# A change to a kernel

A Trainium2 kernel in raw Bass. Each change is traced through the code before it is run; then its result is given, and at the end why.

## The inputs

From the reference program:

~~~python
D_MODEL = 1024
BATCH = 1
SEQ = 256
DEPTH = 1
PLE_DIM = 256
EPS = 1e-6
RET_HEADS = 4
RET_DK = 128
RET_DV = 128
RET_CHUNK = 128
SWA_HEADS = 8
SWA_KV_HEADS = 2
SWA_GROUP = SWA_HEADS // SWA_KV_HEADS
SWA_HD = 64
WINDOW = 128
N_GROUPS = 4
EXPERTS_PER_GROUP = 8
N_EXPERTS = N_GROUPS * EXPERTS_PER_GROUP
EXPERT_FF = 256
TOP_K = 2
RET_QK = RET_HEADS * RET_DK
RET_V = RET_HEADS * RET_DV
SWA_Q = SWA_HEADS * SWA_HD
SWA_KV = SWA_KV_HEADS * SWA_HD
IN_SPLITS = (RET_QK, RET_QK, RET_V, RET_V, SWA_Q, SWA_KV, SWA_KV, D_MODEL, D_MODEL)
IN_WIDTH = sum(IN_SPLITS)
DEPTH_2 = 2
CTX_LEN = 256
GRID_W = 64
N_BRANCHES = 3
NA_HEADS = 8
NA_HEAD_DIM = 64
NA_WIDTH = NA_HEADS * NA_HEAD_DIM
NA_WIN_H = 8
NA_WIN_W = 16
GM_GROUPS = 4
GM_CHUNK = 128
GM_GROUP_DIM = 128
GM_WIDTH = GM_GROUPS * GM_GROUP_DIM
MLA_HEADS = 8
MLA_Q_RANK = 256
MLA_KV_RANK = 128
MLA_NOPE = 64
MLA_ROPE = 32
MLA_V = 64
MLA_QK = MLA_NOPE + MLA_ROPE
ROPE_AXIS_PAIRS = MLA_ROPE // 4
ROPE_THETA = 10000.0
def setup_inputs(seed=0):
    out = dict(first_inputs(seed))
    for name, value in second_inputs(seed + 1).items():
        if name != "x":
            out[name + "_2"] = value
    return out
def setup_inputs(seed=0):
    import zlib
    import numpy as np
    out = dict(_drawn_inputs(seed))
    spreads = {}
    factors = {'ret_gn_g': 3.67,
     'q_norm_g': 4.237,
     'k_norm_g': 4.325,
     'b_router_group': 3.081,
     'b_router_expert': 2.678,
     'ple_gate_norm_g': 8.0,
     'ple_norm_g': 6.32,
     'ctx_2': 3.168,
     'g_norm1_2': 8.0,
     'g_norm2_2': 5.313,
     'na_q_gain_2': 8.0,
     'na_k_gain_2': 8.0,
     'na_rpb_2': 43.308,
     'gm_ln_g_2': 8.0,
     'gm_ln_b_2': 8.0,
     'gm_b_s_2': 8.0,
     'mla_cq_gain_2': 8.0,
     'mla_ckv_gain_2': 8.0,
     'mla_w_uq_2': 2.936,
     'mla_q_gain_2': 8.0,
     'mla_k_gain_2': 8.0,
     'attn_sinks': 8.0}
    for name, (base, spread) in spreads.items():
        noise = np.random.default_rng([zlib.crc32(name.encode()), seed]).standard_normal(out[name].shape)
        drawn = base * np.exp(spread * noise) if base else spread * noise
        out[name] = jnp.asarray(drawn.astype(out[name].dtype))
    for name, factor in factors.items():
        out[name] = (out[name] * factor).astype(out[name].dtype)
    return out
~~~

## The kernel

This version passes the check below. Parts that the changes do not touch are left out, as marked.

~~~python
from contextlib import ExitStack
import numpy as np
import concourse.bass as bass
from concourse import mybir
F32 = mybir.dt.float32
F32R = mybir.dt.float32r
ALU = mybir.AluOpType
ACT = mybir.ActivationFunctionType
AX = mybir.AxisListType
P = 128
D = 1024
KD = D // P
S = 256
ST = S // P
EPS = 1e-6
# ... lines 16 to 24 left out
MLA_H, MLA_QK, MLA_NOPE, MLA_ROPE, MLA_V = 8, 96, 64, 32, 64
# ... lines 26 to 40 left out
LC_G, LC_B, LC_WS, LC_BS, N_LC = 0, 512, 1024, 1536, 2048
# ... lines 42 to 48 left out
X_UPDATES = 7 * KD
ACC = 4
# ... lines 51 to 57 stand in the diff
FULL = 8
GROUPS_O = 16
# ... lines 60 to 66 stand in the diff
    def __init__(self):
        self.blocks = []
# ... lines 69 to 71 left out
        self.tile_at = {}
        self.freed = {}
# ... lines 74 to 84 left out
        self.tile_at[name] = len(self.tiles)
        self.tiles.append((name, reader))
        self.read[reader] += 1
        self.freed[name] = (reader, self.read[reader])
# ... lines 89 to 121 left out
        for hf in range(2):
# ... lines 123 to 151 left out
        for hf in range(2):
# ... lines 153 to 160 left out
def make_plan(t):
    plan = Plan()
    plan.tile("n_mix", "act")
# ... lines 164 to 186 left out
    plan.n_before_moe = len(plan.blocks)
# ... lines 188 to 193 left out
    for l in range(2):
        L = f"B{l}"
# ... lines 196 to 212 left out
        def raw(i):
# ... lines 214 to 237 left out
def program(nc, t, out):
    plan = make_plan(t)
    ctx = ExitStack()
    with ctx:
        def sb(name, shape, dtype=F32):
            return ctx.enter_context(nc.sbuf_tensor(name, shape, dtype))
# ... lines 244 to 248 left out
        def sem(name):
            return ctx.enter_context(nc.semaphore(name))
# ... lines 251 to 254 left out
        A, AR = views("A", [P, 16384], "AR", [P, 16384])
        BR = sb("BR", [P, 4096])
        SQ = sb("SQ", [P, 2, 512])
        SCR, CR = views("SCR", [P, BUFS * 2 * CHUNK], "CR", [P, BUFS, 2, CHUNK])
        R = sb("R", [P, 2, 512])
        TMP = sb("TMP", [P, 2, 512])
        CST = sb("CST", [P, 3, P])
        VEC = sb("VEC", [P, N_VEC])
        LC = sb("LC", [P, N_LC])
        ROPE = sb("ROPE", [P, 2 * S + 2 * MLA_QK])
# ... lines 265 to 267 left out
        JUNK = sb("JUNK", [P, D])
        IDS = sb("IDS", [P, GROUPS_O], mybir.dt.int32)
        PS = ctx.enter_context(nc.psum_tensor("PS", [P, 8, 512], F32))
# ... lines 271 to 273 left out
        KR_AT = ROPE[0:MLA_ROPE, 2 * S + MLA_QK:2 * S + 2 * MLA_QK]
# ... lines 275 to 278 left out
        def vec(name, k=0):
            at = VEC_AT[name][0] + k
            return VEC[:, at:at + 1]
# ... lines 282 to 301 left out
        SC = cut(14336, 2, D)
# ... lines 303 to 319 left out
        BELOW = RT[:, 496:496 + 32 * GROUPS_O].rearrange("p (j e) -> p j e", j=GROUPS_O)
        COUNT = RT[:, 1008:1008 + GROUPS_O]
# ... lines 322 to 327 stand in the diff
        landed = [sem(f"weights_landed{i}") for i in range(RING)]
        loaded_x = sem("loaded_x")
# ... lines 330 to 332 left out
        tile_ready = sem("tile_ready")
        freed = {"act": sem("tile_freed_by_act"), "dve": sem("tile_freed_by_dve")}
# ... lines 335 to 337 left out
        silu_c, evac = sem("silu_c"), sem("evacuated")
# ... lines 339 to 348 left out
        over_landed = [sem(f"overflow_chunk_landed{i}") for i in range(OW)]
# ... lines 350 to 362 left out
        ml_sq, ml_rstd = sem("mla_squares"), sem("mla_rstd")
        gv_stats, gv_rstd, lc_loaded, bias_loaded = (sem("gv_stats"), sem("gv_rstd"), sem("lc_loaded"),
                                                     sem("bias_loaded"))
        hid_sq = sem("hid_square")
        hid_hi, hid_ready, x_ready, gv_ready = sem("hid_high"), sem("hid_ready"), sem("x_ready"), sem("gv_ready")
# ... lines 368 to 375 stand in the diff
            T = 2 * S if l == 0 else S
            return dict(
                T=T, NQ=cut(0, 4, T), NK=cut(2048, 4, 512), NV=cut(4096, 4, 512), YN=cut(6144, 4, T),
                U=cut(8192, 4, T), GV=cut(10240, T // P, 512), CQ=cut(12288, 2, T), CKV=cut(13312, 1, 512),
                KR=A[0:MLA_ROPE, 13824:14336], YM=cut(14336, 4, T), MQ=cut(0, MLA_H, T), MV=cut(4096, 4, 512),
# ... lines 381 to 386 stand in the diff
            if T == S:
                hi = {0: 0, 1: 2048, 2: 0}[b]
# ... lines 389 to 396 left out
        def chunk_views(i):
            b, k0, kn, c0, cn = plan.chunks[i]
            _, _, kt, cols = plan.blocks[b]
# ... lines 400 to 407 left out
            return whole[:, at:at + 3 * CHUNK].rearrange("p (e n) -> p e n", e=3)
        def over_slot(n):
# ... lines 410 to 416 stand in the diff
        def wait_expert_used(eng, n):
            b, c = divmod(n, EXP_CHUNKS)
            if c == EXP_CHUNKS - 1:
                eng.wait_ge(y_ready, 2 * b + 2)
            else:
                eng.wait_ge(moe_used, (EXP_CHUNKS - 1) * b + c + 1)
        def wait_landed(eng, n):
            eng.wait_ge(moe_landed[n % NW], 16 * (n // NW + 1))
            eng.wait_ge(over_landed[n % OW], 16 * (n // OW + 1))
# ... lines 426 to 491 left out
        def _(sp):
# ... lines 493 to 495 left out
            def wait_used(n):
                kind, count = plan.block_end[plan.blocks[n][0]]
                sp.wait_ge(tile_ready if kind == "tile" else lo_done, count)
# ... lines 499 to 506 left out
            for dst, src in ((BR[:, 0:t["mask1"].shape[1]], t["mask1"]), (SM[0:1, 256:256 + 36], t["b_r"]),
# ... lines 508 to 510 left out
                sp.dma_start(dst, src).then_inc(loaded_in, 16)
# ... lines 512 to 514 left out
            def load_expert_chunk(n):
# ... lines 516 to 519 left out
                elif n < NW:
                    sp.wait_ge(tile_ready, after_router)
# ... lines 522 to 541 left out
            sp.wait_ge(stored, 16 * KD // 2)
        @block.gpsimd
# ... lines 544 to 550 stand in the diff
            def load_overflow(n, j, dst, landed_at):
                gp.indirect_dma_start(
                    out=dst, out_offset=None, in_=rows_of,
                    in_offset=bass.IndirectOffsetOnAxis(ap=IDS[:, j:j + 1], axis=0),
                    element_offset=(n % EXP_CHUNKS) * P * CHUNK,
                    bounds_check=(N_EXP - 1) * EXP_CHUNKS * P + P - 1, oob_is_err=False).then_inc(landed_at, 16)
# ... lines 557 to 562 stand in the diff
                    if n >= OW:
                        wait_expert_used(gp, n - OW)
                    load_overflow(n, r, over_slot(n), over_landed[n % OW])
# ... lines 566 to 581 stand in the diff
            gp.wait_ge(mod_used, 2 * MOD_TILES)
            gp.dma_start(BR[:, :], t["na_bias"][1]).then_inc(bias1_loaded, 16)
        @block.tensor
        def _(pe):
# ... lines 586 to 594 left out
            def open_tile(name):
                n = plan.tile_at[name]
                if n >= ACC:
                    reader, count = plan.freed[plan.tiles[n - ACC][0]]
                    pe.wait_ge(freed[reader], count)
                return PS[:, n % ACC, :]
            def weights(name):
                n = plan.block_at[name]
                _, _, kt, cols = plan.blocks[n]
                pe.wait_ge(landed[n % RING], 16 * (n // RING + 1))
                return ring[:, n % RING, 0:kt * cols].rearrange("p (k n) -> p k n", k=kt)
            def fm(W, tile, c0, M, rhs, kt, T):
# ... lines 607 to 609 left out
                mm.then_inc(tile_ready, 1)
# ... lines 611 to 620 left out
            def fm3(tile, T, x=None):
# ... lines 622 to 628 left out
                mm.then_inc(tile_ready, 1)
            def fm3_first(tiles, T):
                banks = [open_tile(tile) for tile in tiles]
                W = [split_weights() for _ in tiles]
                for k in range(KD):
                    pe.wait_ge(normed, waits.pop(0))
                    for bank, w in zip(banks, W):
                        mm = product(bank[:, 0:T], [part[:, k, :] for part in w], (HH[:, k, 0:T], HL[:, k, 0:T]),
                                     k, k == 0, k == KD - 1)
                        if k == KD - 1:
                            mm.then_inc(tile_ready, 1)
# ... lines 640 to 926 left out
            for l in range(2):
# ... lines 928 to 932 left out
                def project(name, T, n=4):
                    behind = norms_behind(l, name) if name in ("q", "cq", "u") else {}
                    for j in range(n):
                        fm3(f"{L}{name}{j}", T)
                        for norm_tile, _ in behind.get(j, []):
                            _, sq, lhs, _, _ = items[int(norm_tile[6:])]
# ... lines 939 to 944 left out
                            mm.then_inc(tile_ready, 1)
# ... lines 946 to 956 left out
                for q in range(T // P):
# ... lines 958 to 963 left out
                    mm.then_inc(tile_ready, 1)
# ... lines 965 to 968 left out
                Wq, Wk = weights(L + "uq"), weights(L + "ukv")
                def raw(i):
                    bank, hd = open_tile(f"{L}raw{i}"), i % MLA_H
                    if i < MLA_H:
                        for k in range(2):
# ... lines 974 to 983 stand in the diff
                        raw(i + 1)
                    Ti = T if i < MLA_H else 512
                    bank = open_tile(f"{L}ss{i}")
                    pe.wait_ge(ml_sq, c["ml"] + i + 1)
                    pe.matmul(bank[0:MLA_QK, 0:Ti], ONES[0:MLA_QK, 0:MLA_QK], SQ[0:MLA_QK, i % 2, 0:Ti], start=True,
                              stop=True).then_inc(tile_ready, 1)
                    bank = open_tile(f"{L}rx{i}")
                    pe.wait_ge(freed["dve"], plan.freed[f"{L}raw{i}"][1])
                    src = b["MQ"][0:MLA_QK, i, 0:S] if i < MLA_H else b["MK"][0:MLA_QK, i - MLA_H, 0:S]
                    pe.matmul(bank[0:MLA_QK, 0:S], ROT, src, start=True, stop=True).then_inc(tile_ready, 1)
                c["ml"] += 2 * MLA_H
                for j in range(4):
                    bank = open_tile(f"{L}mv{j}")
                    pe.matmul(bank, b["CKV"][:, 0, j * P:j * P + P],
                              Wk[:, 0, MLA_H * MLA_QK:MLA_H * MLA_QK + 512], start=True, stop=True
                              ).then_inc(tile_ready, 1)
# ... lines 1000 to 1025 left out
        def _(act):
# ... lines 1027 to 1037 left out
            def split(name):
                while c["chunk"] < plan.split_by[plan.tile_at[name]]:
                    i = c["chunk"]
                    c["chunk"] += 1
                    b = plan.chunks[i][0]
                    act.wait_ge(landed[b % RING], 16 * (b // RING + 1))
                    if i >= BUFS:
                        kind, count = plan.chunk_end[i - BUFS]
                        act.wait_ge(tile_ready if kind == "tile" else part_used, count)
                    src, hi, _ = chunk_views(i)
                    act.activation(hi, src, ACT.Copy).then_inc(hi_done, 1)
            def bank(name):
                split(name)
                act.wait_ge(tile_ready, plan.tile_at[name] + 1)
                return bank_of(name)
# ... lines 1053 to 1057 left out
            def ln_exp():
                act.preload_act_table_set("natural_log_exp_and_others")
            def norm_square(k, src, sq, x_tiles=None):
# ... lines 1061 to 1064 left out
                act.activation(sq(k), src(k), ACT.Square).then_inc(squares, 1)
            def norm(tile, n, src, sq, T, inv, x_tiles=None, r=0, k0=0):
# ... lines 1067 to 1069 left out
                inverse_root(tile, R[:, r, 0:T], inv, T).then_inc(rstd, 1)
# ... lines 1071 to 1081 left out
            def evacuate(name, dst, func=ACT.Copy, M=P, T=512):
                act.activation(dst, bank(name)[0:M, 0:T], func).then_inc(freed["act"], 1)
# ... lines 1084 to 1118 left out
            def merge(L, ys, Y, T):
                n = len(ys)
                def merged_high(k):
                    c["merged"] += 1
                    act.wait_ge(merged, c["merged"])
# ... lines 1124 to 1129 stand in the diff
                                if L == "A" and b == 0:
                                    act.wait_ge(ret_done, j + 1)
                                act.activation(branch_parts(b, T)[0][:, j, :], ys[b][:, j, 0:T], ACT.Copy
                                               ).then_inc(branch_hi, 1)
                            if b or hf:
                                prev = f"{L}o{b if hf else b - 1}{1 - hf}{j}"
                                act.wait_ge(freed["dve"], plan.freed[prev][1])
# ... lines 1137 to 1139 left out
                for j in range(4):
                    split(f"{L}o{n - 1}1{j}")
                    merged_high(4 + j)
            act.wait_ge(loaded_x, 48)
            norm("n_mix", KD, lambda k: X[:, k, 0:S], lambda k: NS[:, k, 0:S], S, 1.0 / D)
# ... lines 1145 to 1157 stand in the diff
                if j < 3:
                    act.activation(SQ[:, j % 2, :], qk[:, j * 512:j * 512 + 512], ACT.Square).then_inc(hn_sq, 1)
                evacuate(f"rq{j}", RQ[:, j, :], T=S)
                if j < 3:
                    if j == 2:
                        act.wait_ge(hn_done, 1)
                    inverse_root(f"hn1_{j}", R[:, 1 - j % 2, :], 1.0 / 64, 512).then_inc(hn_rstd, 1)
# ... lines 1165 to 1173 left out
            for hd in range(RET_H):
                act.activation(YR[:, hd, :], bank(f"ret_y{hd}")[:, 0:S], ACT.Copy).then_inc(freed["act"], 1)
            act.drain().then_inc(evac, 1)
            yr = YR.rearrange("p h n -> p (h n)")
            for j in range(2):
                act.wait_ge(centred, j + 1)
                act.activation(SQ[:, j, :], yr[:, j * 512:j * 512 + 512], ACT.Square).then_inc(varsq, 1)
            for j in range(2):
                inverse_root(f"ret_var{j}", R[:, j, :], 1.0 / RET_D, 512).then_inc(rstd, 1)
# ... lines 1183 to 1214 left out
            for b in range(ROUNDS):
                nxt = b // 2 + 1
                wait_expert_used(act, EXP_CHUNKS * b + 3)
                act.activation(HID[:, b % 2, :], GU[:, 0:S], ACT.Silu).then_inc(silu_done, 1)
# ... lines 1219 to 1231 left out
            act.wait_ge(freed["act"], plan.freed["ple7"][1])
            for k in range(KD):
                act.activation(PLSQ[:, k, :], PL[:, k, :], ACT.Square).then_inc(squares, 1)
            for j in range(8):
                if j == 2:
                    ln_exp()
                    inverse_root("n_ple", R[:, 1, 0:S], 1.0 / D, S).then_inc(rstd, 1)
# ... lines 1239 to 1245 left out
            for l in range(2):
# ... lines 1247 to 1252 left out
                def square_items(i):
                    for x, sq in zip(items[i][0], items[i][1]):
                        act.activation(sq, x, ACT.Square).then_inc(hn_sq, 1)
# ... lines 1256 to 1270 left out
                act.wait_ge(freed["act"], plan.freed[L + "k3"][1])
                project("q", b["NQ"], T)
                act.wait_ge(freed["act"], plan.freed[f"{L}norm3"][1])
# ... lines 1274 to 1285 left out
                act.activation(rs, rs, ACT.Exp, scale=-0.5).then_inc(gv_rstd, 1)
                act.wait_ge(freed["act"], plan.freed[L + "v3"][1])
# ... lines 1288 to 1290 left out
                attention(na_units(l))
                next_phase()
# ... lines 1293 to 1300 stand in the diff
                        square(i + 1)
                    Ti = T if i < MLA_H else 512
                    if i >= 2:
                        act.wait_ge(ml_done, c["ml"] + i - 1)
                    inverse_root(f"{L}ss{i}", R[0:MLA_QK, i % 2, 0:Ti], 1.0 / MLA_QK, Ti, MLA_QK
                                 ).then_inc(ml_rstd, 1)
                c["ml"] += 2 * MLA_H
                for j in range(4):
                    evacuate(f"{L}mv{j}", b["MV"][:, j, :])
                next_phase()
# ... lines 1311 to 1316 stand in the diff
                if l == 0:
                    act.wait_ge(c_again, 16)
                    act.activation(SC2, SC2, ACT.Silu).then_inc(silu_again, 1)
                def up(g):
                    for j in range(GT):
# ... lines 1322 to 1328 left out
                        act.wait_ge(freed["act"], plan.freed[name][1])
                        act.activation(hidden(g, j, T)[0], relu, ACT.Square).then_inc(hid_hi, 1)
# ... lines 1331 to 1341 left out
        def _(dve):
            ph = [0]
            c = dict(step=0, squares=4 * KD, rstd=0, scaled=0, hn=0, ml=0, unit=0, merged=0, merged_hi=0, branch=0, normed=0, x=0, chunk=0, nh=0,
                     mod=[0, 0])
# ... lines 1346 to 1354 left out
            def split(name):
                while c["chunk"] < plan.split_by[plan.tile_at[name]]:
                    c["chunk"] += 1
                    dve.wait_ge(hi_done, c["chunk"])
                    src, hi, lo = chunk_views(c["chunk"] - 1)
                    dve.tensor_tensor(lo, src, hi, ALU.subtract).then_inc(lo_done, 1)
            def bank(name):
                split(name)
                dve.wait_ge(tile_ready, plan.tile_at[name] + 1)
                return bank_of(name)
            def own(name):
                dve.wait_ge(freed["dve"], plan.freed[name][1])
# ... lines 1367 to 1377 left out
            def norm(n, src, dst, T, gain, r=0):
                wait_rstd()
                for k in range(n):
                    dve.scalar_tensor_tensor(out=dst(k), in0=src(k), scalar=gain(k), in1=R[:, r, 0:T],
                                             op0=ALU.mult, op1=ALU.mult).then_inc(normed, 1)
                c["normed"] += n
            def norm_split(T, gain, shift=None, where=NS):
                wait_rstd()
                parts = [(st, k) for k in range(KD) for st in range(T // S)]
                def scale(st, k):
# ... lines 1388 to 1410 left out
            def attention(units):
                u0 = c["unit"]
                c["unit"] += len(units)
                def maxima(u):
# ... lines 1415 to 1422 left out
                    dve.tensor_scalar(nm, m, x["sink"], -1.0, ALU.max, ALU.mult).then_inc(negmax, 1)
# ... lines 1424 to 1443 left out
            def merge(L, ys, Y, T):
# ... lines 1445 to 1450 left out
                for b in range(n):
                    for j in range(4):
                        split(f"{L}gate{b}0{j}")
                        c["branch"] += 1
                        dve.wait_ge(branch_hi, c["branch"])
# ... lines 1456 to 1462 stand in the diff
                            split(name)
                            dve.wait_ge(freed["act"], plan.freed[gate][1])
                            ps, y = bank(name)[:, 0:T], Y[:, hf * 4 + j, 0:T]
                            dst = y if b == 0 else TMP[:, j % 2, 0:T]
                            dve.tensor_tensor(dst, SG[:, j, 0:T], ps, ALU.mult).then_inc(freed["dve"], 1)
                            own(name)
                            if b:
                                ins = dve.tensor_tensor(y, y, TMP[:, j % 2, 0:T], ALU.add)
                                if b == n - 1:
                                    c["merged"] += 1
                                    ins.then_inc(merged, 1)
                                    dve.wait_ge(merged, c["merged"])
                                    if hf:
# ... lines 1476 to 1482 stand in the diff
            def columns(j):
                r = TMP[:, 1, j * S:j * S + S]
                return r, {n: r[:, i:i + 1] for n, i in dict(gmax=49, gw=50, best=51, m1=104, m2=105, dist=106,
                                                             ratio=107, s=108).items()}
            def route(j):
# ... lines 1488 to 1491 left out
                dve.tensor_copy(r[:, 0:36], bank(name)[:, 0:36]).then_inc(freed["dve"], 1)
# ... lines 1493 to 1528 left out
            def places():
# ... lines 1530 to 1554 left out
                dve.wait_ge(mod_step, sum(c["mod"]))
# ... lines 1556 to 1560 left out
            def overflow_ids(upto):
# ... lines 1562 to 1565 left out
                dve.tensor_scalar(IDS[:, :], COUNT, float(EXP_CHUNKS * P), LOCAL, ALU.mult, ALU.add).then_inc(ids_ready, 1)
# ... lines 1567 to 1578 left out
            def scatter_matrix(b):
# ... lines 1580 to 1590 left out
                dve.scalar_tensor_tensor(out=SCA[:, b % 2, :], in0=ROWS[:, 1, :], scalar=at, in1=TW[:, 1, :],
                                         op0=ALU.is_equal, op1=ALU.add).then_inc(scatter_ready, 1)
            steps = [[(n, st) for n in range(MOD_TILES) for st in range(2 if l == 0 or n < 2 * KD else 1)]
                     for l in range(2)]
            def modulate_next(l):
# ... lines 1596 to 1610 stand in the diff
                    dve.wait_ge(mod_step, done)
                    dve.nop().then_inc(mod_used, 1)
            def modulation_bias(l, n0, n1):
                b0 = VEC_AT["bmod"][0] + MOD_TILES * l
                for st in range(2):
                    last = n1 if l == 0 or st == 0 else min(n1, 2 * KD)
                    if n0 < last:
                        step(dve.tensor_tensor(MOD[:, l, n0:last, st], MOD[:, l, n0:last, st],
                                               VEC[:, b0 + n0:b0 + last], ALU.add))
            dve.wait_ge(loaded_x, 48)
            for name, dim in (("qn_g", SWA_D), ("naq_0", NA_D), ("naq_1", NA_D), ("mq_0", MLA_QK), ("mq_1", MLA_QK)):
                step(dve.tensor_scalar(vec(name), vec(name), dim ** -0.5, None, ALU.mult))
            split("n_mix")
            norm_split(S, lambda st, k: vec("mix_g", k))
            for j in range(4):
# ... lines 1626 to 1635 stand in the diff
                dve.wait_ge(hn_rstd, i + 1)
                x = qk[:, i * 512:i * 512 + 512]
                dve.scalar_tensor_tensor(out=x, in0=x, scalar=vec("qn_g" if i < 2 else "kn_g"), in1=R[:, 1 - i % 2, :],
                                         op0=ALU.mult, op1=ALU.mult).then_inc(hn_done, 1)
# ... lines 1640 to 1644 left out
            dve.wait_ge(loaded_in, 16 * 6)
            for hd in range(RET_H):
                name = f"ret_s{hd}"
                ps = bank(name)
                if hd >= 2:
                    dve.wait_ge(tile_ready, plan.tile_at[f"ret_y{hd - 2}"] + 1)
                dve.tensor_tensor(RSM[:, hd % 2, :], BRET[:, hd, :], ps[:, 0:384], ALU.mult).then_inc(masked, 1)
                dve.wait_ge(masked, hd + 1)
                dve.nop().then_inc(freed["dve"], 1)
            yr = YR.rearrange("p h n -> p (h n)")
            for j in range(2):
                name = f"ret_mean{j}"
                at = slice(j * 512, j * 512 + 512)
                dve.scalar_tensor_tensor(out=yr[:, at], in0=bank(name), scalar=-1.0 / RET_D, in1=yr[:, at],
                                         op0=ALU.mult, op1=ALU.add).then_inc(freed["dve"], 1)
# ... lines 1660 to 1666 left out
            for hd in range(RET_H):
# ... lines 1668 to 1670 left out
                dve.scalar_tensor_tensor(out=YR[:, hd, :], in0=YR[:, hd, :], scalar=vec("ret_b", hd),
                                         in1=RG[:, hd, :], op0=ALU.add, op1=ALU.mult).then_inc(ret_done, 1)
            YA = BR[:, 0:KD * S].rearrange("p (k n) -> p k n", k=KD)
            merge("A", [YR, YS], YA, S)
            for j in range(KD):
                name = f"Aout{j}"
                dve.tensor_tensor(X[:, j, 0:S], X[:, j, 0:S], bank(name)[:, 0:S], ALU.add).then_inc(freed["dve"], 1)
# ... lines 1678 to 1685 stand in the diff
            dve.memset(TMP[:, 0, :], 0.0)
            step(dve.memset(RT[:, 448:544], 0.0))
# ... lines 1688 to 1708 left out
            for b in range(ROUNDS):
                dve.wait_ge(silu_done, b + 1)
                dve.scalar_tensor_tensor(out=HID[:, b % 2, :], in0=HID[:, b % 2, :], scalar=WSLOT[:, b % 2:b % 2 + 1],
                                         in1=GU[:, S:2 * S], op0=ALU.mult, op1=ALU.mult).then_inc(hid_done, 1)
                if b % 2 and b // 2 + 2 < ROUNDS // 2:
                    gather_matrix(b // 2 + 2)
                y_rest(b, 0)
# ... lines 1716 to 1721 stand in the diff
            c["x"] += KD
            dve.wait_ge(x_ready, c["x"])
            split("n_pleg")
            norm_split(S, lambda st, k: vec("pleg_g", k))
            split("n_ple")
            norm(KD, lambda k: PL[:, k, :], lambda k: PL[:, k, :], S, lambda k: vec("ple_g", k), r=1)
            dve.wait_ge(normed, c["normed"])
            for j in range(KD):
                split(f"pleg{j}")
                dve.wait_ge(freed["act"], plan.freed[f"pleg{j}"][1])
                dve.tensor_tensor(TMP[:, j % 2, 0:S], SG[:, j % 4, 0:S], PL[:, j, :], ALU.mult).then_inc(gate_used, 1)
                dve.wait_ge(gate_used, j + 1)
                dve.tensor_tensor(X[:, j, 0:S], X[:, j, 0:S], TMP[:, j % 2, 0:S], ALU.add).then_inc(x_ready, 1)
# ... lines 1735 to 1740 left out
            def gains(l, n):
                g, tile = ((f"g1_{l}", 8), (f"g2_{l}", 32))[n]
                at = VEC_AT[g][0]
# ... lines 1744 to 1750 stand in the diff
            for l in range(2):
                L, b = f"B{l}", lens(l)
                T = b["T"]
                def residual(name, j, tile, last=True):
# ... lines 1755 to 1761 left out
                    ins.then_inc(freed["dve"], 1)
# ... lines 1763 to 1766 left out
                split(f"{L}n1")
                norm_modulated(512, 0, l, 0)
                items = norm_items(l)
                mv = SM[:, 40:40 + 2 * (T // P)].rearrange("p (t s) -> p t s", s=2)
                def project(name, n=4):
# ... lines 1772 to 1780 stand in the diff
                            dve.wait_ge(hn_rstd, c["hn"] + 1)
                            for x, (gain, k) in zip(items[i][0], items[i][4]):
                                w = x.shape[-1]
                                ins = dve.scalar_tensor_tensor(out=x, in0=x, scalar=vec(gain, k),
                                                               in1=R[:, 1 - i % 2, 0:w], op0=ALU.mult, op1=ALU.mult)
# ... lines 1786 to 1789 left out
                project("cq", 2)
                project("ckv", 1)
# ... lines 1792 to 1800 stand in the diff
                    if q_ < T // P - 1:
                        step(ins)
                    else:
# ... lines 1804 to 1817 stand in the diff
                    step(dve.tensor_scalar(v, v, mv[:, q_, 0:1], SM[:, 56 + q_:57 + q_], ALU.subtract, ALU.mult))
                    step(dve.tensor_tensor(v, v, LC[:, LC_G:LC_G + 512], ALU.mult))
                    ins = dve.tensor_tensor(v, v, LC[:, LC_B:LC_B + 512], ALU.add)
# ... lines 1821 to 1831 left out
                for j in range(4):
                    dve.wait_ge(freed["act"], plan.freed[f"{L}u{j}"][1])
                for q_ in range(T // P):
                    u = b["U"][:, :, q_ * P:q_ * P + P]
                    ps = bank(f"{L}mix{q_}").rearrange("p (g n) -> p g n", g=GM_G)
                    dve.tensor_tensor(u, u, ps, ALU.mult).then_inc(freed["dve"], 1)
# ... lines 1838 to 1840 left out
                def head(i):
                    return b["MQ"][0:MLA_QK, i, :] if i < MLA_H else b["MK"][0:MLA_QK, i - MLA_H, :]
                def scale(i):
# ... lines 1844 to 1852 stand in the diff
                    own(f"{L}raw{i}")
                    tmp, x = TMP[0:MLA_QK, i % 2, 0:S], head(i)
                    dve.tensor_tensor(tmp, SIN, bank(name)[0:MLA_QK, 0:S], ALU.mult).then_inc(freed["dve"], 1)
                    own(name)
                    step(dve.tensor_tensor(x[:, 0:S], x[:, 0:S], COS, ALU.mult))
# ... lines 1858 to 1863 stand in the diff
                        scale(i + 1)
                    rotate(i)
                c["ml"] += 2 * MLA_H
                next_phase()
# ... lines 1868 to 1873 stand in the diff
                        add_square(j - 1, T, NS2)
                    residual(f"{L}out{j}", j, 16)
                split(f"{L}n2")
                norm_modulated(T, 1, l, 24, NS2)
                hid0 = FFN // P * l
                def up(g):
                    def rest(j):
# ... lines 1881 to 1883 left out
                        dve.tensor_tensor(lo, SQ[:, j % 2, 0:T], hi, ALU.subtract).then_inc(hid_ready, 1)
                    for j in range(GT):
                        name = f"{L}up{g * GT + j}"
                        split(name)
                        dve.wait_ge(freed["act"], plan.freed[name][1])
# ... lines 1889 to 1891 left out
                        dve.tensor_tensor(SQ[:, j % 2, 0:T], relu, relu, ALU.mult).then_inc(hid_sq, 1)
# ... lines 1893 to 1912 left out
                if l == 0:
                    dve.wait_ge(mod_step, sum(c["mod"]))
# ... lines 1915 to 1969 left out
def layout(i):
# ... lines 1971 to 1979 left out
    vec = [np.full((P, 1), EPS, f), cols(i["mix_norm_g"][0]), cols(i["ffn_norm_g"][0]), cols(i["ple_gate_norm_g"][0]),
# ... lines 1981 to 1990 left out
    lc = np.stack([np.concatenate([rows(i["gm_ln_g_2"][l], P), rows(i["gm_ln_b_2"][l], P),
# ... lines 1992 to 1996 left out
    return dict(
# ... lines 1998 to 2007 left out
        c_rows=np.concatenate([rows(i["c_2"], P), rows(i["c_ctx_2"], P)], axis=1),
# ... lines 2009 to 2022 left out
~~~

## The check

Each version is built for the chip and then run in the instruction-level simulator with its race detector on. The run must end, and the outputs must be finite and agree with the reference within bounds. A version can fail by a data race, a semaphore race, a deadlock, NaN or inf, wrong values, a read of memory that it has not written, or a refusal by the build. The simulator fills memory that was never written with NaN and refuses most reads of bytes that still belong to an earlier tile. The race detector takes semaphore waits and drains, with what follows from them, as order. Queue order serves between TensorE's matmuls and transposes, except in the row-tile case below; on another engine it does not order a compute instruction's write after an earlier compute instruction's read, whatever the distance. It also counts as data races, when nothing orders them, two engines on one PSUM bank and 32-partition quadrant, reads included; two matmuls from different row tiles of one tiling mode into one bank and quadrant; and two Pool instructions in which different Q7 cores both read or both write the same 16 partitions, the cores being counted from each operand's start partition. A wait on an engine's compute instruction covers its earlier compute instructions. Most reads of SBUF or PSUM bytes last written under another tensor's name are refused, padding included.

## Change 1, to the kernel above

~~~diff
--- before.py
+++ after.py
@@ -51,7 +51,8 @@
 N_P = 4
 N_STAT = 6
 MOD_TILES = 6 * KD
-MOD_BEFORE = 21
+MOD_LATE = 14
+MOD_EARLY = 2 * KD
 LANE = 32
 LANES = P // LANE
 ROUNDS = 12
@@ -60,7 +61,7 @@
 ENOUGH = (S - 1) // LANE
 EXP_CHUNKS = 6
 NW = EXP_CHUNKS
-OW = 4
+OW = 3
 def experts_of(r):
     return list(range(3 * r, 3 * r + 3)) if r < FULL else list(range(FULL + 2 * r, FULL + 2 * r + 2))
 class Plan:
@@ -322,6 +323,7 @@
         MW = LC[:, :].rearrange("p (b n) -> p b n", b=2)
         MW2 = BR[:, 0:2 * D].rearrange("p (b n) -> p b n", b=2)
         SC2 = BR[:, 2 * D:4 * D].rearrange("p (s n) -> p s n", s=2)
+        SCM = [x[:, :, :].rearrange("p a n -> p (a n)") for x in (SQ, R)]
         PL = cut(0, KD, S)
         PLSQ = cut(2048, KD, S)
         loaded_in = sem("loaded_in")
@@ -368,8 +370,10 @@
         bias1_loaded = sem("bias1_loaded")
         c_again, silu_again, mod_used, mod_step = (sem("c_loaded_again"), sem("silu_c_again"), sem("w_mod_used"),
                                                    sem("mod_step"))
+        c_between, silu_between = sem("c_loaded_between"), sem("silu_c_between")
         mw_landed = [sem(f"w_mod_landed{i}") for i in range(2)]
         stored = sem("stored")
+        rope_key, rope_key_scaled = sem("rope_key_ready"), sem("rope_key_scaled")
         hn_done, gate_used, ml_done = sem("head_norm_done"), sem("gate_used"), sem("mla_done")
         router_group, router_exp, router_top = sem("router_group"), sem("router_exp"), sem("router_top")
         def lens(l):
@@ -381,6 +385,7 @@
                 MK=BR[:, :].rearrange("p (h n) -> p h n", h=MLA_H),
                 BIAS=BR[:, :].rearrange("p (t h n) -> p t h n", t=ST, h=NA_H),
                 Y=BR[:, 0:KD * T].rearrange("p (k n) -> p k n", k=KD))
+        KRB, KRG = PS[0:MLA_QK, 4, :], A[0:MLA_QK, 10240:10752]
         def part(at, n, T):
             return AR[:, at:at + n * T].rearrange("p (n w) -> p n w", n=n)
         def branch_parts(b, T):
@@ -410,7 +415,7 @@
             s = n % OW
             if s < 2:
                 return BR[:, s * CHUNK:s * CHUNK + CHUNK]
-            return JUNK[:, :] if s == 2 else TMP[:, :, :].rearrange("p a n -> p (a n)")
+            return TMP[:, :, :].rearrange("p a n -> p (a n)")
         def lane_weights(n):
             W = expert_slot(n)
             return [W[:, 0, :], W[:, 1, :], W[:, 2, :], over_slot(n)]
@@ -544,7 +549,7 @@
         def _(gp):
             def load_mod(l, n):
                 i = MOD_TILES * l + n
-                if n >= 2:
+                if n >= 2 and (l, n - 2) not in ((0, MOD_EARLY - 2), (0, MOD_EARLY - 1)):
                     gp.wait_ge(mod_used, i - 1)
                 gp.dma_start((MW, MW2)[l][:, n % 2, :], t["w_mod"][i]).then_inc(mw_landed[n % 2], 16)
             rows_of = t["w_exp"].rearrange("e c p n -> (e c p) n")
@@ -557,6 +562,9 @@
             def overflow():
                 gp.wait_ge(ids_ready, 1)
                 for n in range(EXPERT_CHUNKS):
+                    if n == 5 * EXP_CHUNKS:
+                        for m in range(MOD_LATE, MOD_EARLY):
+                            load_mod(0, m)
                     r = n // EXP_CHUNKS
                     if n == OW - 1:
                         gp.wait_ge(gathered, 4)
@@ -566,16 +574,21 @@
                     if r >= FULL:
                         wait_expert_used(gp, n - NW)
                         load_overflow(n, r + ROUNDS - FULL, expert_slot(n)[:, 2, :], more_landed[n % NW])
-            gp.wait_ge(tile_ready, plan.tile_at["n_mix"] + 1)
-            for n in range(MOD_BEFORE):
+            gp.wait_ge(tile_ready, plan.tile_at["sq3"] + 1)
+            for n in range(MOD_LATE):
                 load_mod(0, n)
             overflow()
-            for n in range(MOD_BEFORE, MOD_TILES):
+            gp.wait_ge(mod_used, MOD_EARLY)
+            gp.dma_start(LC[:, :], t["lc"][0]).then_inc(lc_loaded, 16)
+            gp.wait_ge(ml_done, 2 * MLA_H)
+            for st in range(2):
+                gp.dma_start(SCM[st], t["c_rows"][:, st * D:st * D + D]).then_inc(c_between, 16)
+            gp.wait_ge(tile_ready, plan.tile_at["B0mix3"] + 1)
+            for n in range(MOD_EARLY, MOD_TILES):
                 load_mod(0, n)
-            gp.wait_ge(mod_used, MOD_TILES)
-            gp.dma_start(LC[:, :], t["lc"][0]).then_inc(lc_loaded, 16)
             gp.wait_ge(tile_ready, plan.tile_at["B0out7"] + 1)
             gp.dma_start(BR[:, 2 * D:4 * D], t["c_rows"]).then_inc(c_again, 16)
+            gp.wait_ge(mod_used, MOD_TILES)
             gp.dma_start(LC[:, :], t["lc"][1]).then_inc(lc_loaded, 16)
             for n in range(MOD_TILES):
                 load_mod(1, n)
@@ -974,10 +987,10 @@
                             mm = pe.matmul(bank[0:MLA_QK, 0:T], Wq[:, k, hd * MLA_QK:hd * MLA_QK + MLA_QK],
                                            b["CQ"][:, k, 0:T], start=(k == 0), stop=(k == 1))
                     else:
-                        pe.matmul(bank[0:MLA_QK, :], Wk[:, 0, hd * MLA_QK:hd * MLA_QK + MLA_QK], b["CKV"][:, 0, :],
-                                  start=True, stop=False)
-                        mm = pe.matmul(bank[0:MLA_QK, :], KR_AT, b["KR"], start=False, stop=True)
+                        mm = pe.matmul(bank[0:MLA_QK, :], Wk[:, 0, hd * MLA_QK:hd * MLA_QK + MLA_QK],
+                                       b["CKV"][:, 0, :], start=True, stop=True)
                     mm.then_inc(tile_ready, 1)
+                pe.matmul(KRB, KR_AT, b["KR"], start=True, stop=True).then_inc(rope_key, 1)
                 raw(0)
                 for i in range(2 * MLA_H):
                     if i + 1 < 2 * MLA_H:
@@ -1124,6 +1137,10 @@
                     act.activation(merged_parts(k, T)[0], Y[:, k, 0:T], ACT.Copy).then_inc(merged_hi, 1)
                 for b in range(n):
                     for hf in range(2):
+                        if L == "B0" and b == 0 and hf:
+                            act.wait_ge(c_between, 32)
+                            for st in range(2):
+                                act.activation(SCM[st], SCM[st], ACT.Silu).then_inc(silu_between, 1)
                         for j in range(4):
                             split(f"{L}gate{b}{hf}{j}")
                             if hf == 0:
@@ -1145,13 +1162,13 @@
             norm_high(S)
             for j in range(4):
                 evacuate(f"sq{j}", QK[:, j, :], T=S)
-            act.wait_ge(loaded_in, 16 * 6)
-            act.activation(SC, SC, ACT.Silu).then_inc(silu_c, 1)
-            ln_exp()
             for j in range(SWA_KV):
                 evacuate(f"sk{j}", QK[:, 4 + j, :], T=S)
             for j in range(ST):
                 evacuate(f"sv{j}", SV[:, j, :], T=P)
+            act.wait_ge(loaded_in, 16 * 6)
+            act.activation(SC, SC, ACT.Silu).then_inc(silu_c, 1)
+            ln_exp()
             act.wait_ge(freed["act"], plan.freed[f"sk{SWA_KV - 1}"][1])
             qk = QK.rearrange("p j n -> p (j n)")
             for j in range(4):
@@ -1293,8 +1310,12 @@
                 ln_exp()
                 def square(i):
                     Ti = T if i < MLA_H else 512
-                    act.activation(SQ[0:MLA_QK, i % 2, 0:Ti], bank(f"{L}raw{i}")[0:MLA_QK, 0:Ti], ACT.Square
-                                   ).then_inc(ml_sq, 1)
+                    M = MLA_QK if i < MLA_H else MLA_NOPE
+                    if MLA_H <= i < MLA_H + 2:
+                        act.wait_ge(rope_key, l + 1)
+                        act.wait_ge(tile_ready, plan.tile_at[f"{L}ss{i - 2}"] + 1)
+                        act.activation(SQ[MLA_NOPE:MLA_QK, i % 2, :], KRB[MLA_NOPE:MLA_QK, :], ACT.Square)
+                    act.activation(SQ[0:M, i % 2, 0:Ti], bank(f"{L}raw{i}")[0:M, 0:Ti], ACT.Square).then_inc(ml_sq, 1)
                 square(0)
                 for i in range(2 * MLA_H):
                     if i + 1 < 2 * MLA_H:
@@ -1311,6 +1332,8 @@
                 attention(mla_units(l))
                 next_phase()
                 merge(L, [b["YN"], b["U"], b["YM"]], b["Y"], T)
+                if l == 0:
+                    act.wait_ge(mod_used, MOD_TILES)
                 norm(f"{L}n2", KD, lambda k: X[:, k, 0:T], lambda k: NS2[:, k, 0:T], T, 1.0 / D,
                      lambda k: f"{L}out{k}")
                 norm_high(T, lambda st, k: MOD[:, l, 24 + k, st:st + 1], NS2)
@@ -1456,7 +1479,15 @@
                         hi, lo = branch_parts(b, T)
                         dve.tensor_tensor(lo[:, j, :], ys[b][:, j, 0:T], hi[:, j, :], ALU.subtract
                                           ).then_inc(branch_split, 1)
+                        if L == "B0" and b:
+                            for _ in range(3):
+                                modulate_next(0)
                     for hf in range(2):
+                        if L == "B0" and hf:
+                            for j in range(4):
+                                split(f"{L}gate{b}{hf}{j}")
+                                for _ in range(3 if b else 4):
+                                    modulate_next(0)
                         for j in range(4):
                             name = f"{L}o{b}{hf}{j}"
                             gate = f"{L}gate{b}{hf}{j}"
@@ -1476,7 +1507,7 @@
                                         merged_rest(j)
                                 else:
                                     step(ins)
-                            if L == "A":
+                            if L == "A" and (j % 2 or b and not hf):
                                 modulate_next(0)
                 for j in range(4):
                     merged_rest(4 + j)
@@ -1596,15 +1627,18 @@
                 if c["mod"][l] == len(steps[l]):
                     return
                 n, st = steps[l][c["mod"][l]]
+                early = l == 0 and n < MOD_EARLY
                 c["mod"][l] += 1
                 done = sum(c["mod"])
-                if c["mod"][l] == 1:
+                if st == 0 and n == 0:
                     dve.wait_ge((silu_c, silu_again)[l], 1)
+                if l == 0 and st == 0 and n == MOD_EARLY:
+                    dve.wait_ge(silu_between, 2)
                 if done > 1:
                     dve.wait_ge(mod_step, done - 1)
                 if st == 0:
                     dve.wait_ge(mw_landed[n % 2], 16 * (MOD_TILES // 2 * l + n // 2 + 1))
-                dve.tensor_tensor_reduce(out=JUNK[:, :], in0=(MW, MW2)[l][:, n % 2, :], in1=(SC, SC2)[l][:, st, :], scale=1.0,
+                dve.tensor_tensor_reduce(out=JUNK[:, :], in0=(MW, MW2)[l][:, n % 2, :], in1=SC2[:, st, :] if l else SC[:, st, :] if early else SCM[st], scale=1.0,
                                          scalar=0.0, op0=ALU.mult, op1=ALU.add,
                                          accum_out=MOD[:, l, n, st:st + 1]).then_inc(mod_step, 1)
                 if c["mod"][l] == len(steps[l]) or steps[l][c["mod"][l]][0] > n:
@@ -1626,10 +1660,8 @@
                 split(f"sq{j}")
             for j in range(SWA_KV):
                 split(f"sk{j}")
-                modulate_next(0)
             for j in range(ST):
                 split(f"sv{j}")
-                modulate_next(0)
             qk = QK.rearrange("p j n -> p (j n)")
             for i in range(3):
                 split(f"hn1_{i}")
@@ -1678,8 +1710,6 @@
                 own(name)
                 c["x"] += 1
                 dve.nop().then_inc(x_ready, 1)
-                if j < KD - 2:
-                    modulate_next(0)
             dve.memset(TMP[:, 1, :], 0.0)
             split("n_ffn")
             norm_split(S, lambda st, k: vec("ffn_g", k), where=NS2)
@@ -1716,6 +1746,8 @@
                 y_rest(b, 1)
                 if b + 1 < ROUNDS:
                     scatter_matrix(b + 1)
+                if 2 <= b < ROUNDS - 2:
+                    modulate_next(0)
             dve.wait_ge(scattered, ROUNDS)
             for d in range(KD):
                 dve.tensor_tensor(X[:, d, 0:S], X[:, d, 0:S], acc(d), ALU.add).then_inc(x_ready, 1)
@@ -1744,7 +1776,7 @@
                 for s in range(2 if n == 0 or l == 0 else 1):
                     step(dve.scalar_tensor_tensor(out=MA[:, n, s, :], in0=MOD[:, l, tile:tile + KD, s], scalar=1.0,
                                                   in1=VEC[:, at:at + KD], op0=ALU.add, op1=ALU.mult))
-            assert c["mod"][0] >= 4 * KD
+            assert c["mod"][0] == 2 * MOD_EARLY
             dve.wait_ge(mod_step, c["mod"][0])
             modulation_bias(0, 0, 2 * KD)
             gains(0, 0)
@@ -1772,9 +1804,6 @@
                     behind = norms_behind(l, name) if name in ("q", "cq", "u") else {}
                     for j in range(n):
                         split(f"{L}{name}{j}")
-                        if l == 0 and name != "u":
-                            for _ in range(3 if name in ("ckv", "kr") else 2):
-                                modulate_next(0)
                         for tile, _ in behind.get(j, []):
                             i = int(tile[6:])
                             split(tile)
@@ -1792,9 +1821,6 @@
                 project("kr", 1)
                 for q_ in range(T // P):
                     split(f"{L}gv{q_}")
-                    if l == 0:
-                        for _ in range(4):
-                            modulate_next(0)
                     dve.wait_ge(freed["act"], plan.freed[f"{L}gv{q_}"][1])
                     step(dve.bn_stats(SM[:, 192:198], b["GV"][:, q_, :]))
                     ins = dve.bn_aggr(mv[:, q_, :], SM[:, 192:198])
@@ -1804,14 +1830,6 @@
                         ins.then_inc(gv_stats, 1)
                 for j in range(4):
                     split(f"{L}v{j}")
-                    if l == 0:
-                        for _ in range(4):
-                            modulate_next(0)
-                if l == 0:
-                    assert c["mod"][0] == len(steps[0])
-                    dve.wait_ge(mod_step, c["mod"][0])
-                    modulation_bias(0, 2 * KD, MOD_TILES)
-                    gains(0, 1)
                 dve.wait_ge(lc_loaded, 16 * (l + 1))
                 def gating_norm(q_):
                     v = b["GV"][:, q_, :]
@@ -1844,9 +1862,13 @@
                     Ti = T if i < MLA_H else 512
                     name = f"{L}raw{i}"
                     dve.wait_ge(ml_sq, c["ml"] + i + 1)
-                    dve.tensor_scalar(head(i)[:, 0:Ti], bank(name)[0:MLA_QK, 0:Ti],
-                                      vec(f"mq_{l}" if i < MLA_H else f"mk_{l}")[0:MLA_QK], None, ALU.mult
-                                      ).then_inc(freed["dve"], 1)
+                    gain = vec(f"mq_{l}" if i < MLA_H else f"mk_{l}")[0:MLA_QK]
+                    if i < MLA_H:
+                        dve.tensor_scalar(head(i)[:, 0:Ti], bank(name)[0:MLA_QK, 0:Ti], gain, None, ALU.mult
+                                          ).then_inc(freed["dve"], 1)
+                    else:
+                        dve.scalar_tensor_tensor(out=head(i), in0=bank(name)[0:MLA_QK, :], scalar=gain, in1=KRG,
+                                                 op0=ALU.mult, op1=ALU.add).then_inc(freed["dve"], 1)
                 def rotate(i):
                     Ti = T if i < MLA_H else 512
                     name = f"{L}rx{i}"
@@ -1858,6 +1880,9 @@
                     step(dve.tensor_tensor(x[:, 0:S], x[:, 0:S], tmp, ALU.add))
                     dve.wait_ge(ml_rstd, c["ml"] + i + 1)
                     dve.tensor_tensor(x[:, 0:Ti], x[:, 0:Ti], R[0:MLA_QK, i % 2, 0:Ti], ALU.mult).then_inc(ml_done, 1)
+                dve.wait_ge(rope_key, l + 1)
+                dve.tensor_scalar(KRG, KRB, vec(f"mk_{l}")[0:MLA_QK], None, ALU.mult).then_inc(rope_key_scaled, 1)
+                dve.wait_ge(rope_key_scaled, l + 1)
                 scale(0)
                 for i in range(2 * MLA_H):
                     if i + 1 < 2 * MLA_H:
@@ -1868,6 +1893,11 @@
                 attention(mla_units(l))
                 next_phase()
                 merge(L, [b["YN"], b["U"], b["YM"]], b["Y"], T)
+                if l == 0:
+                    assert c["mod"][0] == len(steps[0])
+                    dve.wait_ge(mod_step, c["mod"][0])
+                    modulation_bias(0, MOD_EARLY, MOD_TILES)
+                    gains(0, 1)
                 for j in range(KD):
                     split(f"{L}out{j}")
                     if l == 0 and j >= 2:
~~~

### Trace

1. Hunks in order.
 - Constants: `MOD_BEFORE = 21` becomes `MOD_LATE = 14` and `MOD_EARLY = 16`; `OW` goes from 4 to 3, so there are three `over_landed` semaphores.
 - `SCM` views SQ and R as two [128, 1024] rows. New semaphores are `c_between`, `silu_between`, `rope_key` and `rope_key_scaled`.
 - `KRB` is PSUM bank 4, partitions 0 to 95. `KRG` is A columns 10240 to 10751.
 - `over_slot`: slot 2 is now TMP, so JUNK leaves the ring.
 - gpsimd: `load_mod` exempts n = 16 and 17; tiles 14 and 15 load inside `overflow()` at n = 30; LC, c rows and tiles 16 to 47 load later.
 - PE: the rope key product leaves the per-head group and goes once into KRB.
 - ACT: SiLU of SC moves later, SCM gets its own SiLU, and `square` takes rope rows from KRB.
 - DVE: `modulate_next` calls move, scale of keys adds KRG, and the assert becomes `== 2 * MOD_EARLY`.

2. OW = 3. Slots 0 and 1 are BR columns 0 to 2047 and slot 2 is TMP. TMP is 2 × 512 = 1024 columns, the same as a chunk. The guard `if n == OW - 1: gp.wait_ge(gathered, 4)` now fires at n = 2, the first TMP load. It previously fired at n = 3, then TMP's first load, so the guard followed the buffer. Reuse waits for chunk n − 3. For n = 3 that is chunk 0, `moe_used >= 1`, with count 16·2 on `over_landed[0]`. This part is consistent.

3. JUNK during MoE. No chunk lands in it now, so the eight `tensor_tensor_reduce` calls in the rounds can write it. Consecutive steps are chained by `mod_step`. Their SC operand sits at A 14336; the views that could overlap it in MoE are left out.

4. KRB. Does bank 4 meet another user? Tiles rotate through banks 0 to 3. Attention's use is separated by `next_phase()`, whose PE body is left out. DVE reads KRB first, before `scale(0)`. ACT reads it at i = 8 after `tile_ready` for ss6. Tile order is raw6, ss5, rx5, raw7, ss6, so `open_tile(ss6)` waits for raw6 freed by DVE's `scale(6)`. That follows the `rope_key_scaled` wait, so the DVE read of bank 4 is complete before the ACT read.

5. SQ rows 64 to 95 in the key half. At i = 8 and 9 they are written across all 512 columns, after ss6 and ss7. At i = 10 to 15 only rows 0 to 63 change, and the rope rows are the same for every head, so the sums agree with the old ones. The ss matmul waits on `ml_sq`, which covers the unsignalled activation before it.

6. KRG overlays GV. DVE takes all mix tiles by `bank(f"{L}mix{q_}")` before writing it, so PE's reads of GV are finished. MQ ends at 4096, MV at 6144 and U at 10240, so none of them overlaps 10240 to 10751. `scalar_tensor_tensor` has one PSUM input and one SBUF input, which the Trainium skill's PSUM page allows on VectorE.

7. Modulation counts. Each `modulate_next(0)` does one step, and each early tile has two. `mod_used` rises by one after a tile's second step. In the visible code the merge of "A" has `j % 2 or b and not hf`: b = 0 gives 2 + 2, and b = 1 gives 4 + 2, so 10 calls. The rounds give b = 2 to 9, 8 calls. The removed calls are sk 2, sv 2, six merge calls and six in Aout. Visible total is 18, and the assert demands 32. The other 14 must therefore stand in left-out DVE lines.

8. Is 14 plausible? The old visible count before the rounds was 2 + 2 + 16 + 6 = 26. Old loading of tile 20 ahead of `overflow()` waited for `mod_used >= 19`, 38 steps, so at least 12 hidden calls lie before the rounds. With 14 hidden calls, the new count before the rounds is at most Y = 24, twelve tiles. That fits `MOD_LATE = 14`: tile 13 waits for `mod_used >= 12`. A larger Y would break the assert, since Y + 8 would exceed 32.

9. gpsimd at n = 30. The loop top runs `load_mod(0, 14)` and `load_mod(0, 15)` before anything of chunk 30 is issued. Tile 14 waits for `mod_used >= 13`, 26 steps: with Y = 24 these are complete after the calls of b = 2 and b = 3. Tile 15 waits for `mod_used >= 14`, 28 steps. The exemption names only n − 2 equal to 14 or 15, so n = 15 is not exempt. After b = 4 the count is 27. Step 28 is the call at the end of b = 5.

10. Can DVE reach the end of b = 5 without chunk 30? Its iteration starts with `dve.wait_ge(silu_done, 6)`. ACT gives that after `wait_expert_used(act, 33)`, that is `moe_used >= 5·5 + 4`. PE must consume chunks 30 to 33 for it, and `lane_weights` includes `over_slot(n)`. `wait_landed(30)` demands `over_landed[0] >= 16·11`. Chunks 0, 3, … 27 give only 16·10. The eleventh increment comes from the chunk 30 gather, queued on gpsimd behind the wait for step 28. The PE call site is left out, but this is the only landing wait defined for these chunks.

11. Could another path supply step 28? Tile 13 was loaded before `overflow()`, so data is not the obstacle; only the call's place is. Hidden calls after the rounds would lower Y and lengthen the wait. Hidden calls inside the old rounds are excluded by JUNK having been a landing slot there. The circle is gpsimd → DVE's b = 5 → ACT → PE → chunk 30 → gpsimd.

12. The later places. SCM in B0 loads after `ml_done >= 16`, so R's readers are finished, and the last ss matmul preceded them for SQ. From there tiles 16 and on use SCM with `silu_between >= 2`. Calls there: b = 0, hf = 1 gives 16; b = 1 and 2 give 12 + 12 each; the total is 64 steps, matching 32 tiles.

13. Weighing: the rope key change closes, its riskiest access being ACT's read of bank 4, closed by raw6's freeing. The wait for tile 15 ahead of chunk 30 is met first, in round 5, on every schedule. If hidden calls were more numerous, the assert would stop the build instead, but the sizing of `MOD_LATE` points to 24. The forecast is a deadlock.

Verdict before the run: it deadlocks (chance of passing: 5 in 100).

### Result

The version deadlocked.

~~~text
DeadlockException: Deadlock detected!
simulate(): machine quiescent with 50 timeline(s) still parked — deadlock:
  core 0 I-13483: parked on SemWait { wait: SyncWait { sync_type: semaphore, id: 159, ant_name: Some("expert_chunk_used"), wait_mode: sem_ge_imm, wait_value: Some(29), wait_reg: None }, receive_overhead_ns: 8 }
  core 0 I-17284: parked on SemWait { wait: SyncWait { sync_type: semaphore, id: 172, ant_name: Some("moe_silu"), wait_mode: sem_ge_imm, wait_value: Some(6), wait_reg: None }, receive_overhead_ns: 7 }
[cut]
~~~

## Trying a fix

Steps 9 and 10 found it: ACT's `expert_chunk_used` 29 is chunk 33, and `moe_silu` 6 parks DVE in round 5, before step 28. The message is cut before gpsimd. Each load needs a place after its releasing round's chunks, yet early enough for its first step.

~~~diff
--- before.py
+++ after.py
@@ -563,7 +563,6 @@
                 gp.wait_ge(ids_ready, 1)
                 for n in range(EXPERT_CHUNKS):
-                    if n == 5 * EXP_CHUNKS:
-                        for m in range(MOD_LATE, MOD_EARLY):
-                            load_mod(0, m)
+                    if n in (7 * EXP_CHUNKS, 8 * EXP_CHUNKS):
+                        load_mod(0, MOD_LATE + n // EXP_CHUNKS - 7)
                     r = n // EXP_CHUNKS
                     if n == OW - 1:
~~~

Tile 14 now waits at n = 42 for step 26, tile 15 at n = 48 for step 28. With 24 earlier steps, rounds 3 and 5 supply these from chunks already issued. Tile 14 is needed at the end of round 6; chunk 41's gather needs only chunk 38 used, so gpsimd gets there first. Tile 15 likewise precedes round 8. The remaining risk is later: `SCM` over SQ and R, and LC's reuse, rest partly on left-out lines. Chance of passing: 72 in 100.

The patched version passed the check.

The run confirms that the two loads at n = 42 and n = 48 no longer stop the gathers; the patched version was not run on a chip. The patch cures the fault and keeps the eight round calls. Both loads now stand later in the queue: tile 14 just ahead of chunk 42's gather, tile 15 just ahead of chunk 48's. By the count, both loads at n = 42 would also do. That placement was not run.

## Why change 1 failed

An in-order queue may wait only for a count that can be reached without anything that the queue issues after the wait; the debugging page of the Trainium skill lists unsatisfiable semaphore waits as a cause of hangs, so a chip would hang as well. Before the change, `overflow()` held no modulation load: those from tile `MOD_BEFORE` on stood behind all its gathers.

The trace in hindsight. The forecast of a deadlock was right. Step 10 decided it: it placed the stop where the message shows ACT and DVE parked. Step 9's count, 24 + 3 = 27 against the 28 needed, fits a park in round 5. Steps 7 and 8 rested on left-out calls: 18 visible, so 14 hidden. Step 7 lists the removed calls only up to the `assert`; the diff also removes those in `project` and in the `gv` and `v` loops. The run reached simulation, so the `assert` on 32 held, and step 13's alternative of a build stop is settled. The wait for tile 13, queued ahead of `overflow()`, was passed, which together with the `assert` makes 24 earlier steps exact. Step 10 also leaned on an unprinted PE call site. Steps 4 to 6 and 12 concern lines that the patch leaves as they were, and the patched version passed.

To carry over. When a wait is put into an in-order queue, count whether the value it waits for can be reached without anything that the queue issues after it.
